# A change to a kernel

A Trainium2 kernel in Tile. Each change is traced through the code before it is run; then its result is given, and at the end why.

## The inputs

From the reference program:

~~~python
D_MODEL = 1024
BATCH = 1
SEQ = 1024
DEPTH = 1
DEC_BATCH = 1
DEC_SEQ = 64
PAST_LEN = 512
CHUNK = 64
N_HEADS_A = 16
N_KV_A = 4
HEAD_DIM_A = 64
GROUP_A = N_HEADS_A // N_KV_A
WINDOW = 128
WINDOW_CHUNKS = WINDOW // CHUNK
BAND = (WINDOW_CHUNKS + 1) * CHUNK
ROT_DIM = HEAD_DIM_A // 4
ROPE_THETA = 500000.0
WIDTH_A = N_HEADS_A * HEAD_DIM_A
KV_WIDTH_A = N_KV_A * HEAD_DIM_A
N_HEADS_B = 8
HEAD_DK_B = 128
HEAD_DV_B = 128
CONV_W = 4
QK_WIDTH_B = N_HEADS_B * HEAD_DK_B
WIDTH_B = N_HEADS_B * HEAD_DV_B
CONV_CH = 2 * QK_WIDTH_B + WIDTH_B
SPLITS = (WIDTH_A, KV_WIDTH_A, KV_WIDTH_A, WIDTH_A, CONV_CH, N_HEADS_B, N_HEADS_B, WIDTH_B, D_MODEL, D_MODEL)
D_IN = sum(SPLITS)
ALPHA = (2.0 * DEPTH) ** 0.25
BETA_INIT = (8.0 * DEPTH) ** -0.25
LN_EPS = 1e-5
RMS_EPS = 1e-6
L2_EPS = 1e-6
NEG_INF = -1e30
kernel_name = "hybrid_swa_sink_gated_deltanet_stream_step"
_first_inputs = setup_inputs
_narrow_inputs = setup_inputs
~~~

The reference program's inputs, by name, type and shape:

~~~text
x_prompt: float32 [1, 1024, 1024]
x_sample: float32 [1, 64, 1024]
cache_attn_k: float32 [1, 128, 4, 64]
cache_attn_v: float32 [1, 128, 4, 64]
state_conv: float32 [1, 3, 3072]
state_delta: float32 [1, 8, 128, 128]
w_in: float32 [1024, 8720]
attn_sinks: float32 [16]
conv_w: float32 [4, 3072]
a_log: float32 [8]
dt_bias: float32 [8]
delta_norm_w: float32 [128]
w_o_attn: float32 [1024, 1024]
w_o_delta: float32 [1024, 1024]
w_out: float32 [1024, 1024]
ln_g: float32 [1024]
ln_b: float32 [1024]
~~~

## The kernel

This version passes the check below. Parts that the changes do not touch are left out, as marked.

~~~python
import itertools
from contextlib import ExitStack, contextmanager, nullcontext
import numpy as np
import concourse.bacc as bacc
import concourse.bass as bass
import concourse.tile as tile
from concourse import mybir
from concourse.bass_utils import run_bass_kernel_spmd
F32 = mybir.dt.float32
F32R = mybir.dt.float32r
I32 = mybir.dt.int32
U8 = mybir.dt.uint8
AF = mybir.ActivationFunctionType
ALU = mybir.AluOpType
AX = mybir.AxisListType
PSUM = bass.MemoryType.PSUM
DRAM = bass.MemoryType.DRAM
D = 1024
SEQ = 1024
DEC = 64
NT = SEQ + DEC
KT = 8
PAST = 512
CH = 64
NCH = SEQ // CH + 1
NPAIR = 4
ALPHA = 2.0 ** 0.25
LN_EPS = 1e-5
RMS_EPS = 1e-6
L2_EPS = 1e-6
GROUPS = ((0, 384), (384, 384), (768, 320))
PBW = 8 * NT
EARLY, LATE, LATER = (0, 1, 2, 3, 4, 5, 6, 7), (2, 3, 4, 5, 6, 7, 0, 1), (4, 5, 6, 7, 0, 1, 2, 3)
KW = SEQ + 128 + DEC
HN = NT // 4
QUARTERS = tuple((i * HN, HN) for i in range(4))
SWAPMASK = [i + 8 if i % 16 < 8 else i - 8 for i in range(32)]
KSWAPMASK = [i + 8 if i < 8 else i - 8 if i < 16 else i for i in range(32)]
HS = (slice(0, 64), slice(64, 128))
SHORT = 2310
BLOCKS = (70000, 76000, 52000, 79000)
NORM = 11984
STEP = (2200, 2100, 1450)
PROD = 3672
UNIT = 8797
EDGE = False
READY = (4, 6)
GATES = (0, 1, 1, 0)
CGROUPS = ((0, 4), (4, 4), (8, 4), (12, 4), (16, 1))
class Build:
    def __init__(self, nc, tc, I, O):
        self.nc, self.tc, self.I, self.O = nc, tc, I, O
        self.n = 0
        self.order = EARLY
        self.hp = 0
        self.wn = 0
    def nm(self, s):
        self.n += 1
        return f"{s}_{self.n}"
    @contextmanager
    def urgent(self):
        tc = self.tc
        p = tc.cur_priority
        tc.cur_priority = self.hp
        yield
        self.hp = tc.cur_priority
        tc.cur_priority = p
    def t(self, pool, shape, tag, dt=F32, bufs=None):
        kw = {} if bufs is None else {"bufs": bufs}
        return pool.tile(shape, dt, tag=tag, name=self.nm(tag), **kw)
    def ps(self, shape=(128, 512)):
        return self.bgp.tile([128, 512], F32, tag="bg", name=self.nm("bg"), bufs=5)
    def pjt(self):
        return self.pjp.tile([128, 512], F32, tag="pj", name=self.nm("pj"), bufs=3)
    def split(self, hi, lo, raw, pin=False):
        i = self.nc.scalar.activation(hi, raw, AF.Copy)
        if pin:
            self.tc.keep_in_program_order(i)
        self.nc.vector.tensor_tensor(lo, raw, hi.bitcast(F32), ALU.subtract)
    def rsqrt(self, out, a, tag, w):
        nc = self.nc
        ti = self.t(self.tiny, [128, w], tag + "i", I32)
        tf = self.t(self.tiny, [128, w], tag + "f")
        m = out.shape[0]
        ti, tf = ti[:m], tf[:m]
        nc.vector.tensor_scalar(ti, a.bitcast(I32), 1, None, ALU.logical_shift_right)
        nc.vector.tensor_scalar(out.bitcast(I32), ti, -1.0, float(0x5F3759DF), ALU.mult, ALU.add)
        for _ in range(3):
            nc.vector.tensor_tensor(tf, out, out, ALU.mult)
            nc.vector.scalar_tensor_tensor(tf, tf, -0.5, a, ALU.mult, ALU.mult)
            nc.vector.scalar_tensor_tensor(out, tf, 1.5, out, ALU.add, ALU.mult)
    def mm(self, o, l, r, start=True, stop=True, skip=False):
        self.tc.keep_in_program_order(self.nc.tensor.matmul(o, l, r, start=start, stop=stop, skip_group_check=skip))
    def tr(self, o, x):
        self.tc.keep_in_program_order(self.nc.tensor.transpose(o, x, self.ident))
    def weave(self, chain, fill, scale=1.0):
        tc = self.tc
        need = 0
        base = tc.cur_priority
        lead, rest = base, base + 400_000
        for want in chain:
            lead = tc.cur_priority
            tc.cur_priority = rest
            need += want * scale
            while need > 0:
                n = next(fill, None)
                if n is None:
                    need = 0
                else:
                    need -= n
            rest = tc.cur_priority
            tc.cur_priority = lead
        tc.cur_priority = rest
    @staticmethod
    def drain(work):
        for _ in work:
            pass
    def weights(self, parts=1, also=None):
        nc = self.nc
        with self.urgent():
            raw = self.t(self.wp, [128, KT, 128], "wraw", bufs=2)
            hi = self.t(self.wp, [128, KT, 128], "whi", F32R, bufs=2)
            lo = self.t(self.wp, [128, KT, 128], "wlo", F32R, bufs=2)
            for i in range(parts):
                k = slice(i * KT // parts, (i + 1) * KT // parts)
                nc.sync.dma_start(raw[:, k], self.I["w_tiles"][self.wn][:, k])
                if also:
                    also(i)
            for i in range(parts):
                k = slice(i * KT // parts, (i + 1) * KT // parts)
                self.split(hi[:, k], lo[:, k], raw[:, k])
            self.wn += 1
        return hi, lo
    def mm3(self, ps, hi, lo, kt, a, n, first, last):
        xk = self.ring[kt]
        self.mm(ps, hi[:, kt, :], xk[:, 0, a : a + n], first, False)
        yield n
        self.mm(ps, hi[:, kt, :], xk[:, 1, a : a + n], False, False)
        yield n
        self.mm(ps, lo[:, kt, :], xk[:, 0, a : a + n], False, last)
        yield n
    def project(self, evac, edge=False, w=None, soon=False):
        hi, lo = w or self.weights()
        pss = [None] * 3
        if edge:
            for g, (a, n) in enumerate(GROUPS):
                pss[g] = self.ps() if bool(w) == EDGE else self.pjt()
            for i, kt in enumerate(self.order):
                for g, (a, n) in enumerate(GROUPS):
                    yield from self.mm3(pss[g][:, :n], hi, lo, kt, a, n, i == 0, i == KT - 1)
            with self.urgent():
                for g, (a, n) in enumerate(GROUPS):
                    evac(g, a, n, pss[g][:, :n])
        else:
            for g, (a, n) in enumerate(GROUPS):
                ps = self.pjt()
                for kt in range(KT):
                    yield from self.mm3(ps[:, :n], hi, lo, kt, a, n, kt == 0, kt == KT - 1)
                with self.urgent() if soon else nullcontext():
                    evac(g, a, n, ps[:, :n])
    def load_x(self):
        nc = self.nc
        raw = self.raw = [self.t(self.rp2, [128, NT], "ring2", bufs=12) for _ in range(KT)]
        self.ring = [self.t(self.rp, [128, 2, NT], "ring", F32R) for _ in range(KT)]
        self.w0 = []
        def load(k, a, n, q):
            q.dma_start(raw[k][:, a : a + n], self.I["xT"][k, :, a : a + n])
        with self.urgent():
            act = self.t(self.vb, [128, 8], "act")
            nc.gpsimd.memset(act[:, 0:1], 0.0)
            nc.scalar.activation(act[:, 0:1], act[:, 0:1], AF.Copy)
        for g, (a, n) in enumerate(GROUPS):
            def also(i):
                for k in (2 * i, 2 * i + 1):
                    load(k, a, n, nc.sync)
            if g < 2:
                self.w0.append(self.weights(4 if g == 0 else 2, also if g == 0 else None))
            with self.urgent():
                if g > 0:
                    for k in range(KT):
# ... lines 181 to 184 left out
    def fetch(self, src, raw, order=range(KT)):
        for kt in order:
            self.nc.sync.dma_start(raw[kt], src[kt])
    def refill(self, raw, src, order):
        self.order = order
        self.fetch(src, raw, [k for k in order if k < len(raw)])
        w = self.weights()
        raw = list(raw)
        while len(raw) < KT:
            raw.append(self.t(self.wp, [128, NT], "wraw", bufs=2))
            with self.urgent():
                self.fetch(src, raw, (len(raw) - 1,))
        self.reload(raw)
        return w
    def reload(self, raw):
        new = []
        for kt in self.order:
            with self.urgent():
                xk = self.t(self.rp, [128, 2, NT], "ring", F32R)
                self.split(xk[:, 0, :], xk[:, 1, :], raw[kt])
            new.append(xk)
        self.ring = [new[self.order.index(kt)] for kt in range(KT)]
    def consts(self):
        nc, I = self.nc, self.I
        cf = self.t(self.cp, [128, 2 * 128 + 2 * 64], "cf")
        nc.sync.dma_start(cf, I["cf"])
        c = lambda i: cf[:, i * 128 : (i + 1) * 128]
        self.ident, self.stru2 = c(0), c(1)
        self.later = self.t(self.cp, [128, 128], "later", F32R)
        nc.scalar.activation(self.later, self.stru2, AF.Copy)
        c = lambda i: cf[:, 256 + i * 64 : 256 + (i + 1) * 64]
        self.cmask, self.id64 = (c(i) for i in range(2))
        self.masks = self.t(self.cp, [128, 2, 32], "masks", U8)
        mf = self.t(self.vb, [128, 384], "rsh", bufs=2)[:, :64].rearrange("p (a b) -> p a b", a=2)
        nc.sync.dma_start(mf, I["masks"])
        nc.vector.tensor_copy(self.masks, mf)
        sm = self.t(self.cp, [128, 24 * 4 + 24 * 3 + 4 + 4 + 1 + 8 + 12], "sm")
        nc.sync.dma_start(sm, I["small"])
        self.convw = sm[:, 0:96].rearrange("p (t j) -> p t j", j=4)
        self.sconv = sm[:, 96:168].rearrange("p (t j) -> p t j", j=3)
        self.alog, self.dtb, self.dnw = sm[:, 168:172], sm[:, 172:176], sm[:, 176:177]
        self.sink = sm[:, 177:185].rearrange("p (g u) -> p g u", u=2)
        self.m4, self.m16, self.m32, self.m64 = sm[:, 185:189], sm[:, 189:191], sm[:, 191:195], sm[:, 195:197]
        self.nsink = self.t(self.cp, [128, 4, 2], "nsink")
        nc.vector.tensor_scalar(self.nsink, self.sink, -1.0, None, ALU.mult)
        self.ncv = self.t(self.cp, [128, 24, 2, 3], "ncv")
        self.cg = []
        for i in range(2):
            c = self.t(self.ws, [128, HN], "u", bufs=6)[:, :256]
            nc.sync.dma_start(c, I["cg"][:, i * 256 : i * 256 + 256])
            self.cg += [c[:, :128], c[:, 128:]]
    def sums_x(self):
        self.T = {}
        late, parts = [], []
        sub = lambda d, x, y: self.nc.gpsimd.tensor_tensor(d, x, y, ALU.subtract)
        for k in range(4):
            (b11, b12), (b21, b22) = (
                [x.rearrange("p (g h n) -> p h g n", g=2, h=2)[:, h] for h in range(2)] for x in (self.raw[k], self.raw[4 + k]))
            t3 = self.t(self.vb, [128, 2, HN], "t3")
            t4 = self.t(self.vb, [128, 2, HN], "t4", bufs=4)
            sub(t3, b22, b12)
            sub(b11, b12, b11)
            sub(b22, b22, b11)
            sub(t4, b21, b22)
            late.append(t4)
            yield
            for i, x in ((2, b22), (1, b11), (3, t3)):
                d = self.T[i, k] = self.t(self.rp2, [128, 2, 2, HN], "ring2", F32R, bufs=12)
                self.split(d[:, 0], d[:, 1], x, True)
            yield
        with self.urgent():
            self.place_last(late)
    def place_last(self, src):
        for k in range(4):
            d = self.ring[k].rearrange("p s (g h n) -> p s h g n", g=2, h=2)[:, :, 1]
            self.split(d[:, 0], d[:, 1], src[k])
    def restore_x(self):
        raws = []
        for j in range(2):
            raw = self.t(self.wp, [128, 2, 2, HN], "wraw", bufs=2)
            for k in range(2):
                src = self.I["xT"][2 * j + k].rearrange("p (g h n) -> p h g n", g=2, h=2)[:, 1]
                self.nc.sync.dma_start(raw[:, k], src)
            raws += [raw[:, 0], raw[:, 1]]
        with self.urgent():
            self.place_last(raws)
    def operand(self, name, k, g):
        if name[0] == "T" and name != "T4":
            d = self.T[int(name[1]), k]
            return d[:, 0, g], d[:, 1, g]
        kt, h = {"B11": (k, 0), "T4": (k, 1), "B21": (4 + k, 0), "B22": (4 + k, 1)}[name]
        c = slice((2 * g + h) * HN, (2 * g + h + 1) * HN)
        return self.ring[kt][:, 0, c], self.ring[kt][:, 1, c]
    def weights7(self):
        nc = self.nc
        out = []
        with self.urgent():
            raw = []
            for m in range(2):
                r = self.t(self.wp, [128, KT, 128], "wraw", bufs=2)
                nc.sync.dma_start(r, self.I["w_tiles"][self.wn + m])
                raw.append(r)
            self.wn += 2
            a11, a12, a21, a22 = (raw[m][:, 4 * k : 4 * k + 4] for m in range(2) for k in range(2))
            S = self.t(self.ws, [128, 2, 4, 128], "sums")
            s1, s2, s3, s4 = S[:, 0], S[:, 1], a21, a12
            sub = lambda d, x, y, op: nc.gpsimd.tensor_tensor(d, x, y, op)
            sub(s1, a21, a22, ALU.add)
            sub(s2, s1, a11, ALU.subtract)
            sub(s3, a11, a21, ALU.subtract)
            for i, x in enumerate((a11, a12, s2, s1, s3, a22, s4)):
                if i == 2:
                    sub(s4, a12, s2, ALU.subtract)
                pool, tag, bufs = ((self.wp, "whi", 2), (self.wp, "wlo", 2), (self.ws, "wx", 3))[(0, 1, 2, 0, 1, 2, 2)[i]]
                w = self.t(pool, [128, KT, 128], tag, F32R, bufs=bufs)
                self.split(w[:, :4], w[:, 4:], x)
                out.append((w[:, :4], w[:, 4:]))
        return out
    def product(self, ps, w, name, g, first, last):
        hi, lo = w
        for k in range(4):
            xh, xl = self.operand(name, k, g)
            for i, (l, r) in enumerate(((hi, xh), (hi, xl), (lo, xh))):
                self.mm(ps[:, :HN], l[:, k], r, first and k == 0 and i == 0, last and k == 3 and i == 2, True)
                yield HN
    def stream(self, jobs):
        nc = self.nc
        tail = None
        def keep(ps):
            u = self.t(self.ws, [128, HN], "u", bufs=6)
            with self.urgent():
                nc.scalar.activation(u, ps[:, :HN], AF.Copy)
            return u
        for wide, evac in jobs:
            W = self.weights7()
            for gs in ((0, 1),) if wide else ((0,), (1,)):
                cols = [(2 * g * HN, (2 * g + 1) * HN) for g in gs]
                bank = lambda: [self.ps() if i else self.pjt() for i in range(len(gs))]
                def both(banks, w, name, first, last, gs=gs, W=W):
                    for ps, g in zip(banks, gs):
                        yield from self.product(ps, W[w], name, g, first, last)
                A = bank()
# ... lines 327 to 330 left out
                B = bank()
                yield from both(B, 1, "B21", True, True)
                for ps, c, p in zip(B, cols, p1):
                    evac(0, c[0], ps[:, :HN], p)
                yield from both(A, 2, "T2", False, False)
                u2 = [keep(ps) for ps in A]
                C = bank()
# ... lines 338 to 340 left out
                for ps, c, u in zip(C, cols, u3):
                    evac(1, c[1], ps[:, :HN], u)
                def rest(evac=evac, both=both, cols=cols, A=A, C=C, u2=u2):
                    yield from both(A, 5, "T4", False, True)
                    for ps, c in zip(A, cols):
                        evac(1, c[0], ps[:, :HN], None)
                    yield from both(C, 6, "B22", False, True)
                    for ps, c, u in zip(C, cols, u2):
                        evac(0, c[1], ps[:, :HN], u)
                tail = rest()
        yield from tail
    def land(self, dst, ps, add):
        with self.urgent():
            if add is None:
                self.nc.scalar.activation(dst, ps, AF.Copy)
            else:
                self.nc.vector.tensor_tensor(dst, ps, add, ALU.add)
    def vab(self):
        nc, I = self.nc, self.I
        wt = []
        for k in (0, 4):
            wr = self.t(self.wp, [128, 4, 272], "wraw", bufs=2)
            parts = [self.t(pool, [128, 4, 272], tag, F32R, bufs=b)
                     for pool, tag, b in (((self.ws, "wx", 3), (self.ws, "wx", 3)) if k == 0 else ((self.ws, "wx", 3), (self.vb, "wt", 1)))]
            with self.urgent():
                nc.sync.dma_start(wr, I["w_vab"][k : k + 4].rearrange("k p c -> p k c"))
                self.split(*parts, wr)
            wt.append(parts)
        hi, lo = ([wt[kt // 4][s][:, kt % 4] for kt in range(KT)] for s in range(2))
        self.V = self.t(self.ap, [128, 9, 256], "V")
        abt = self.t(self.ap, [128, 9, 16], "abt")
        with self.urgent():
            rest = self.rest(self.t(self.wp, [128, KT, 128], "whi", F32R, bufs=2), self.ring)
        nc.vector.memset(abt, 0.0)
        for t in range(9):
            m = 128 if t < 8 else 64
            ps = self.pjt()
            o = ps[:m, :272]
            for kt in range(KT):
                if t < 8:
                    xh, xl = (self.ring[kt][:, s, t * 128 : t * 128 + m] for s in (0, 1))
                    self.mm(o, xh, hi[kt], kt == 0, False)
                    self.mm(o, xl, hi[kt], False, False)
                    self.mm(o, xh, lo[kt], False, kt == KT - 1)
                else:
                    self.mm(ps[:, :272], rest[:, kt], hi[kt], kt == 0, False)
                    self.mm(ps[:, :272], rest[:, kt], lo[kt], False, kt == KT - 1)
            with self.urgent():
                nc.scalar.activation(self.V[:m, t, :], ps[:m, :256], AF.Copy)
                nc.scalar.activation(abt[:m, t, :], ps[:m, 256:272], AF.Copy)
        with self.urgent():
            for dst, c in ((self.V, slice(0, 256)), (abt, slice(256, 272))):
                nc.vector.tensor_tensor(dst[:m, 8, :], ps[64:128, c], dst[:m, 8, :], ALU.add)
        return abt
    def plain(self, abt):
        nc = self.nc
        work = self.early()
        sums = self.sums_x()
        self.weave(self.gates(abt), work)
        for _ in sums:
            for _ in range(18):
                next(work, None)
        self.drain(work)
    def early(self):
        nc = self.nc
        for t in range(2):
            def ev(g, a, n, ps):
                th = self.t(self.vb, [128, 384], ("rraw", "rsh")[g % 2], bufs=2)[:, :n]
                nc.scalar.activation(th, ps, AF.Tanh, scale=0.5)
                nc.vector.scalar_tensor_tensor(th, th, 1.0, ps, ALU.add, ALU.mult)
                nc.sync.dma_start(self.zA[t, :, a : a + n], th)
            yield from self.project(ev, soon=True)
    def gates(self, abt):
        nc = self.nc
        swap, tri2, onelo, onehi = self.cg
        yield 24 * 384
        sw = self.ps()
        self.mm(sw[:, :144], swap, abt.rearrange("p t c -> p (t c)"))
        sw = sw[:, :144].rearrange("p (t c) -> p t c", c=16)
        scr = self.t(self.vb, [128, 384], "scr")
        gb = scr[:, 0:144].rearrange("p (t c) -> p t c", c=8)
        g4 = gb.rearrange("p (t two) c -> p t two c", two=2)
        nc.vector.tensor_copy(g4[0:64, :, 0, :], abt[0:64, :, 0:8])
        nc.vector.tensor_copy(g4[64:128, :, 0, :], sw[64:128, :, 8:16])
        nc.vector.tensor_copy(g4[0:64, :, 1, :], sw[0:64, :, 0:8])
        nc.vector.tensor_copy(g4[64:128, :, 1, :], abt[64:128, :, 8:16])
        gbr = gb.rearrange("p c k -> p k c")
        W = [128, 4, NCH]
        a, aa, ex = (scr[:, 144 + 68 * i : 212 + 68 * i].rearrange("p (k c) -> p k c", c=NCH) for i in range(3))
        g = a
        nc.vector.tensor_tensor(a, gbr[:, 0:4, :NCH], self.dtb[:, :, None].to_broadcast(W), ALU.add)
        nc.scalar.activation(aa, a, AF.Abs)
        nc.scalar.activation(ex, aa, AF.Exp, scale=-1.0)
        nc.scalar.activation(aa, ex, AF.Ln, bias=1.0)
        nc.vector.scalar_tensor_tensor(g, a, 0.0, aa, ALU.max, ALU.add)
        ea = scr[:, 348:352]
        nc.scalar.activation(ea, self.alog, AF.Exp)
        nc.vector.tensor_scalar(ea, ea, -1.0, None, ALU.mult)
        nc.vector.tensor_tensor(g, g, ea[:, :, None].to_broadcast(W), ALU.mult)
        self.ghi, self.glo = (self.t(self.cp, W, s, F32R) for s in ("ghi", "glo"))
        self.split(self.ghi, self.glo, g)
        be = self.t(self.cp, W, "beta")
        nc.scalar.activation(be, gbr[:, 4:8, :NCH], AF.Exp, scale=-1.0)
        nc.vector.tensor_scalar(be, be, 1.0, None, ALU.add)
        nc.vector.reciprocal(be, be)
        self.beta = be
        gf = g.rearrange("p a c -> p (a c)")
        yield 24 * 384
        ps = self.ps()
        cols = 4 * NCH
        for i, m in enumerate((tri2, self.stru2, onelo, onehi)):
            self.mm(ps[:, i * cols : (i + 1) * cols], m, gf)
        dec = self.t(self.cp, [128, 4, 4, NCH], "dec")
        nc.scalar.activation(dec.rearrange("p a b c -> p (a b c)"), ps[:, : 4 * cols], AF.Exp)
        self.egc, self.kd, egl0, egl1 = (dec[:, i] for i in range(4))
        self.egl = (egl0, egl1)
        self.negc = self.t(self.cp, W, "negc")
        nc.vector.tensor_scalar(self.negc, self.egc, -1.0, None, ALU.mult)
        self.egs = self.t(self.cp, W, "egs")
        for h in range(2):
            nc.vector.tensor_copy(self.egs[HS[h]], self.egc[HS[1 - h]])
    def rope(self, raw, sh, a, n, swap):
        nc = self.nc
        nc.vector.stream_shuffle(sh, raw, swap)
        nc.vector.tensor_tensor(raw, raw, self.cosT[:, a : a + n], ALU.mult)
        nc.vector.tensor_tensor(sh, sh, self.sinT[:, a : a + n], ALU.mult)
    def load_rope(self, pool, name):
        cs = self.t(pool, [128, 2, NT], "cs")
        self.nc.sync.dma_start(cs, self.I[name])
        self.cosT, self.sinT = cs[:, 0], cs[:, 1]
    def branch_a_keys(self):
        nc, I = self.nc, self.I
        self.load_rope(self.vb, "rope")
        def put(gp, src, dst):
            n = src.shape[-1]
            for s, part in enumerate(self.key_parts(src)):
                for hf in range(2):
                    nc.sync.dma_start(self.k_d[gp, :, 2 * s + hf, dst : dst + n], part[HS[hf]].bitcast(F32))
        for g, (a, n) in enumerate(GROUPS):
            for gp in range(2):
                ps = self.ps()[:, :n]
                for kt in range(KT):
                    self.drain(self.mm3(ps, *self.w0[gp], kt, a, n, kt == 0, kt == KT - 1))
                raw, sh = (self.t(self.vb, [128, 384], x, bufs=2)[:, :n] for x in ("rraw", "rsh"))
                nc.scalar.activation(raw, ps, AF.Copy)
                self.rope(raw, sh, a, n, KSWAPMASK)
                nc.vector.tensor_tensor(raw, raw, sh, ALU.add)
                w = min(n, SEQ - a)
                put(gp, raw[:, :w], a)
                if g == 2:
                    put(gp, raw[:, w:], SEQ + 128)
                    nc.sync.dma_start(self.O["o_nkp"][:, gp], raw[:, w - 128 : w])
                    nc.sync.dma_start(self.O["o_nks"][:, gp, 64:128], raw[:, w:])
        ck = self.t(self.vb, [128, 384], "rraw", bufs=2)[:, :256].rearrange("p (g n) -> p g n", g=2)
        nc.sync.dma_start(ck, I["cache_k"])
        for gp in range(2):
            put(gp, ck[:, gp], SEQ)
        nc.sync.dma_start(self.O["o_nks"][:, :, 0:64], ck[:, :, 64:128])
    def key_parts(self, src):
        n = src.shape[-1]
        parts = [self.t(self.vb, [128, 384], x, F32R, bufs=2)[:, :n] for x in ("khi", "klo")]
        self.split(*parts, src)
        return parts
    def load_keys(self, gp, c0, n):
        k = self.t(self.at, [128, 2, 2, 256], "keys", F32R, bufs=2)
        for half in HS:
            src = self.k_d[gp, :, :, c0 : c0 + n]
            self.nc.sync.dma_start(k[half].rearrange("p s h x -> p (s h) x")[:, :, :n].bitcast(F32), src)
        return k
    def front(self):
        nc = self.nc
        self.done = False
        def query(j):
            held = {}
            def ev(m, a, ps, add):
                g, h = divmod(a // HN, 2)
                first = (m, g) not in held
                if first:
                    held[m, g] = self.t(self.rq, [128, 2, 2 * HN], "qsp", F32R, bufs=4)
                q = held[m, g]
                parts = [q[:, s, h * HN : (h + 1) * HN] for s in range(2)]
                if j > 0 and add is None:
                    with self.urgent():
                        self.split(*parts, ps)
                else:
                    raw = self.t(self.rq, [128, HN], "rraw", bufs=4)
                    self.land(raw, ps, add)
                    if j == 0:
                        sh = self.t(self.rq, [128, HN], "rsh", bufs=2)
                        self.rope(raw, sh, a, HN, SWAPMASK)
                        nc.vector.tensor_tensor(raw, raw, sh, ALU.add)
                    self.split(*parts, raw)
                if not first:
                    for s in range(2):
                        dst = self.qd[s, 128 * j : 128 * j + 128].rearrange("p (c m i) -> p c m i", m=2, i=CH)[:, :, m]
                        w, c = q[:, s].bitcast(F32), 0 if g == 0 else 32
                        nc.sync.dma_start(dst[:, 9 * g : 9 * g + 8], w[:, c : c + 512].rearrange("p (c i) -> p c i", i=CH))
                        nc.sync.dma_start(dst[:, 8, c : c + 32], w[:, 512 - 16 * c : 544 - 16 * c])
            return ev
        def gate(dst, t, silu):
            def ev(m, a, ps, add):
                src = ps
                if add is not None:
                    src = self.t(self.gsp, [128, HN], "gs", bufs=5)
                    self.land(src, ps, add)
                th = self.t(self.gsp, [128, HN], "gs", bufs=5)
                with self.urgent():
                    nc.scalar.activation(th, src, AF.Tanh, scale=0.5)
                    if silu:
                        nc.vector.scalar_tensor_tensor(th, th, 1.0, src, ALU.add, ALU.mult)
                nc.sync.dma_start(dst[t + m, :, a : a + HN], th)
            return ev
        def jobs():
            yield True, query(0)
            yield True, gate(self.zA, 2, True)
            for j in range(1, 4):
                yield True, query(j)
            yield True, gate(self.zA, 4, True)
            yield True, gate(self.zA, 6, True)
            self.done = True
            for i in range(0, 16 - sum(GATES), 2):
                yield False, gate((self.gA, self.gB)[i // 8], i % 8, False)
        work = self.stream(jobs())
        while not self.done:
# ... lines 565 to 568 left out
    def gate_project(self, tiles):
        nc = self.nc
        for i in tiles:
            dst = (self.gA, self.gB)[i // 8]
            def ev(g, a, n, ps):
                th = self.t(self.mp, [128, 384], "gt", bufs=4)
                nc.scalar.activation(th[:, :n], ps, AF.Tanh, scale=0.5)
                nc.sync.dma_start(dst[i % 8, :, a : a + n], th[:, :n])
            yield from self.project(ev)
    def scores(self, cp, gp, u):
# ... lines 579 to 609 left out
        nc.vector.scalar_tensor_tensor(nm[:, :, :nb], mx[:, :, :nb], -0.125, ns, ALU.mult, ALU.min)
        nc.vector.tensor_tensor(es[:, :, :nb], nm[:, :, :nb], ns, ALU.subtract)
        nc.scalar.activation(es[:, :, :nb], es[:, :, :nb], AF.Exp)
        P = self.t(self.at, [128, 2, 384], "P", bufs=3)
# ... lines 614 to 624 left out
    def flip(self, cp, P):
        nc = self.nc
        PT = self.t(self.at, [128, 3, 2, 128], "PT", bufs=2)
        if cp == 0:
            parts = [(1, 128, 64), (2, 256, 128)]
        elif cp == 8:
            parts = [(0, 0, 128), (1, 128, 64)]
        else:
            parts = [(0, 0, 128), (1, 128, 128), (2, 256, 128)]
        for hf in range(2):
            ps = self.ps()
            for j, c0, w in parts:
                self.tr(ps[:w, j * 128 : (j + 1) * 128], P[:, hf, c0 : c0 + w])
            ev = nc.vector.tensor_copy if hf else nc.scalar.copy
            if 0 < cp < 8:
                ev(PT[:, :, hf, :], ps[:, :384].rearrange("p (j m) -> p j m", m=128))
            else:
                for j, c0, w in parts:
                    ev(PT[:w, j, hf, :], ps[:w, j * 128 : (j + 1) * 128])
        return PT
    def values(self, cp, gp, u, PT, o):
# ... lines 646 to 655 left out
        work = [(p is not full, b, i == 0, i == len(tl) - 1, hf, v, p, j)
                for b, tl in enumerate(terms) for i, (v, p, j) in enumerate(sorted(tl, key=lambda x: x[1] is not full)) for hf in range(2)]
        for _, b, first, last, hf, v, p, j in sorted(work, key=lambda x: x[:2]):
            g = 2 * gp + hf
            self.mm(o[b][HS[hf], 128 * u : 128 * u + 128], v[p, g * 64 : g * 64 + 64], PT[p, j, hf], first, last)
    def attention(self):
# ... lines 662 to 667 left out
        for i in range(len(units) + 3):
            if i > 2:
# ... lines 670 to 672 left out
                if u == 0:
                    o = [self.ps() for _ in range(n)]
                    z = self.t(self.at, [128, 4, 128], "z", bufs=2)[:, :, : 64 * n]
                    nc.sync.dma_start(z, self.zA[4 * gp : 4 * gp + 4, :, cols].rearrange("t p n -> p t n"))
                self.values(cp, gp, u, PT.pop(unit), o)
                if u == 1:
# ... lines 679 to 689 left out
    def pair_project(self, p, qkv):
        nc = self.nc
        self.order = LATER if p == 0 else EARLY
        for s in range(3):
            for h in range(2):
                ct = 8 * s + 2 * p + h
                prev = [None]
                def ev(g, a, n, ps, s=s, h=h, ct=ct, prev=prev):
                    pre = self.t(self.bp, [128, 390], "pre", bufs=2)
                    if g == 0:
                        nc.gpsimd.memset(pre[:, 0:3], 0.0)
                    else:
                        nc.gpsimd.tensor_copy(pre[:, 0:3], prev[0][:, 384:387])
                    if g < 2:
                        nc.scalar.activation(pre[:, 3 : 3 + n], ps, AF.Copy)
                        w = n
                    else:
                        nc.scalar.activation(pre[:, 3:259], ps[:, :256], AF.Copy)
                        nc.gpsimd.tensor_copy(pre[:, 259:262], self.sconv[:, ct, :])
                        nc.scalar.activation(pre[:, 262:326], ps[:, 256:320], AF.Copy)
                        w = 323
                        nc.gpsimd.tensor_copy(self.ncv[:, ct, 0, :], pre[:, 256:259])
                        nc.gpsimd.tensor_copy(self.ncv[:, ct, 1, :], pre[:, 323:326])
                    acc = self.t(self.bp, [128, 384], "acc", bufs=2)
                    th = self.t(self.mp, [128, 384], "gt", bufs=4)
                    cw = lambda j: self.convw[:, ct, j : j + 1]
                    nc.scalar.activation(acc[:, :w], pre[:, 0:w], AF.Copy, scale=cw(0))
                    for j in range(1, 4):
                        nc.vector.scalar_tensor_tensor(acc[:, :w], pre[:, j : j + w], cw(j), acc[:, :w], ALU.mult, ALU.add)
                    nc.scalar.activation(th[:, :w], acc[:, :w], AF.Tanh, scale=0.5)
                    for i, m in ((0, n),) if g < 2 else ((0, 256), (259, 64)):
                        c = (a + (i and 256)) // CH
                        cs = slice(c, c + m // CH)
                        o = qkv[1][:, cs, h] if s == 2 else qkv[0][:, cs, 4 * s + h + 1 - s]
                        v = lambda x: x[:, i : i + m].rearrange("p (c t) -> p c t", t=CH)
                        nc.vector.scalar_tensor_tensor(o, v(th), 1.0, v(acc), ALU.add, ALU.mult)
                        if s == 1:
                            nc.scalar.activation(qkv[0][:, cs, 3 * h], o, AF.Copy)
                    prev[0] = pre
                yield from self.project(ev, edge=p + s + h == 0, w=None if p + s + h else self.first)
                self.ready[p] += 1
    def zb_project(self, p):
        nc = self.nc
        for h in range(2):
            def ev(g, a, n, ps):
                th = self.t(self.mp, [128, 384], "gt", bufs=4)
                nc.scalar.activation(th[:, :n], ps, AF.Tanh, scale=0.5)
                nc.vector.scalar_tensor_tensor(th[:, :n], th[:, :n], 1.0, ps, ALU.add, ALU.mult)
                nc.sync.dma_start(self.zsd[2 * p + h, :, a : a + n], th[:, :n])
            last = p == NPAIR - 1
            yield from self.project(ev, edge=last and h == 1, soon=last)
    def logs(self, p, grp):
        c0, n = grp
        S = [128, n, 64]
        gm = []
        for g in (self.ghi, self.glo):
            t = self.t(self.bp, [128, 4, 64], "w1k", F32R, bufs=5)
            self.nc.gpsimd.tensor_tensor(t[:, :n], self.cmask[:, None, :].to_broadcast(S), g.bitcast(F32)[:, p, c0 : c0 + n, None].to_broadcast(S), ALU.mult)
            gm.append(t)
        return gm
    def decay(self, grp, gm):
        nc = self.nc
        n = grp[1]
        S = [128, n, 64]
        ps = self.ps()
        for i, t in enumerate(gm):
            self.mm(ps[:, : n * 64], self.later, t[:, :n].rearrange("p c i -> p (c i)"), i == 0, i == 1)
        dt = self.t(self.bp, [128, 4, 64], "w1k", bufs=5)
        nc.scalar.activation(dt[:, :n].rearrange("p c i -> p (c i)"), ps[:, : n * 64], AF.Exp)
        nc.gpsimd.tensor_tensor(dt[:, :n], dt[:, :n], self.cmask[:, None, :].to_broadcast(S), ALU.mult)
        return dt
    def products(self, grp, qkv, d, dt):
# ... lines 762 to 764 left out
        S = [128, n, 64]
# ... lines 766 to 776 left out
    def blocks(self, p, d):
        nc = self.nc
        MT = d["MT"]
        W = [128, NCH]
# ... lines 781 to 803 left out
        tf = w2()
        nc.gpsimd.memset(tf, 0.0)
        T = tf.rearrange("p (b i j) -> p b i j", b=2, j=16)
        for b in range(2):
            nc.gpsimd.memset(tf[:, 256 * b : 256 * b + 256 : 17], 1.0)
        tmp = w2().rearrange("p (b i j) -> p b i j", b=2, j=16)
        for i in range(1, 16):
# ... lines 811 to 819 left out
    def prep(self, p, grp, qkv, d, e):
# ... lines 821 to 824 left out
        MT = d["MT"]
        X, V = (self.t(self.bp, [128, 4, 32], s) for s in ("X", "V"))
        Y = self.t(self.bp, [128, 4, 32], "Y", bufs=2)
        U = self.t(self.bp, [128, 4, 128], "U", bufs=2)
        Q = [slice(32 * k, 32 * k + 32) for k in range(4)]
        def spread(dst, src, m, w):
            S = [128, n, m.shape[1], w]
            nc.gpsimd.tensor_tensor(dst[:, :n].rearrange("p c (b j) -> p c b j", j=w), src[:, :, None, :].to_broadcast(S),
                                    m[:, None, :, None].to_broadcast(S), ALU.mult)
        def mul(l, r, quads=(0, 1, 2, 3), shift=0):
            ps = self.ps()
            for i in range(n):
                for q in quads:
                    self.mm(ps[Q[q + shift], i * 32 : i * 32 + 32], l(q, i), r[Q[q], i, :])
            return ps[:, : n * 32].rearrange("p (c i) -> p c i", i=32)
        def turn(t):
            ps = self.ps()
            for i in range(n):
                self.tr(ps[:, i * 128 : (i + 1) * 128], t[:, c0 + i].rearrange("p h t -> p (h t)"))
            return ps[:, : n * 128].rearrange("p (c d) -> p c d", d=128)
        B = [128, n, 128]
# ... lines 846 to 850 left out
        yield SHORT
        y = mul(lambda q, i: MT[Q[q], c0 + i, 32 * (q % 2) : 32 * (q % 2) + 32], X)
        nc.scalar.activation(Y[:, :n], y, AF.Copy)
        yield SHORT
        zu = mul(lambda q, i: Y[Q[q], i, :], V)
        z = mul(lambda q, i: V[Q[q], i, :], Y)
        nc.vector.copy_predicated(X[:, :n], self.masks[:, 0, None, :].to_broadcast([128, n, 32]), z)
        nc.vector.copy_predicated(V[:, :n], self.masks[:, 1, None, :].to_broadcast([128, n, 32]), zu)
# ... lines 859 to 861 left out
        yield SHORT
        y = mul(lambda q, i: MT[Q[q], c0 + i, 32:64], X, (0, 2), 1)
        spread(U, V[:, :n], self.m32, 32)
        Y = self.t(self.bp, [128, 4, 32], "Y", bufs=2)
        for q in (1, 3):
            nc.scalar.activation(Y[Q[q], :n], y[Q[q]], AF.Copy)
        yield SHORT
        zu = mul(lambda q, i: Y[Q[q], i, :], V, (1, 3), -1)
        for q in (0, 2):
            nc.vector.tensor_copy(U[Q[q], :n, 32 * q + 32 : 32 * q + 64], zu[Q[q]])
# ... lines 872 to 877 left out
    def step(self, p, c, i, e, qkv, S, d, out):
        nc = self.nc
        qk = qkv[0]
        if S is not None:
# ... lines 882 to 885 left out
            R = self.t(self.bp, [128, 128], "R", bufs=2)
# ... lines 887 to 892 left out
        else:
            R = e["vs"][:, i]
# ... lines 895 to 919 left out
        nc.scalar.activation(junk, o, AF.Square, accum_out=d["sso"][:, c : c + 1])
        out.append(Sn)
        yield STEP[2]
    def ahead(self, p, qkv, d):
# ... lines 924 to 944 left out
    def steps(self, p, qkv, d):
# ... lines 946 to 949 left out
        for gi, (c0, n) in enumerate(CGROUPS):
# ... lines 951 to 953 left out
            for i in range(n):
                S = d["S0"] if gi == 4 else out[-1]
# ... lines 956 to 987 left out
                nc.scalar.activation(on[:, i], q2[:, c].rearrange("p h t -> p (h t)"), AF.Copy, scale=ro[:, c : c + 1])
            yield SHORT
            ps = self.ps()
            for i in range(n):
                self.tr(ps[:, i * 128 : (i + 1) * 128], on[:, i])
            for h in range(2):
                o = zv[:, h].rearrange("p (c t) -> p c t", t=64)
                nc.vector.scalar_tensor_tensor(o, ps[:, : n * 128].rearrange("p (c h t) -> p h c t", h=2, t=64)[:, 1 - h],
                                               self.dnw, o, ALU.mult, ALU.mult)
            nc.scalar.dma_start(self.prodB[hc].rearrange("h p m -> p h m"), zv)
            yield SHORT
        self.normed += 1
    @staticmethod
    def both(a, b):
        a = iter(a)
        for w in b:
            yield from itertools.islice(a, 2)
            yield w
        yield from a
    def out_a(self, w):
        nc = self.nc
        for t in range(8):
            def ev(g, a, n, ps):
                tg = self.t(self.mp, [128, 384], "gt", bufs=4)
                nc.sync.dma_start(tg[:, :n], self.gA[t, :, a : a + n])
                nc.vector.scalar_tensor_tensor(tg[:, :n], tg[:, :n], 1.0, ps, ALU.add, ALU.mult)
                nc.sync.dma_start(self.hA[t, :, a : a + n], tg[:, :n])
            yield from self.project(ev, edge=t in (0, 7), w=None if t else w)
    def out_b(self, w):
        nc = self.nc
        self.h = self.t(self.pl, [128, KT, NT], "pl")
        self.wo = self.t(self.pl, [128, KT, D], "pl", F32R), self.t(self.fp, [128, KT, D], "wolo", F32R)
        for t in range(8):
            def ev(g, a, n, ps):
                tg = self.t(self.mp, [128, 384], "gt", bufs=4)
                ha = self.t(self.fp, [128, 384], "ha", bufs=2)
                nc.sync.dma_start(ha[:, :n], self.hA[t, :, a : a + n])
                nc.sync.dma_start(tg[:, :n], self.gB[t, :, a : a + n])
                nc.vector.scalar_tensor_tensor(tg[:, :n], tg[:, :n], 1.0, ps, ALU.add, ALU.mult)
                nc.vector.tensor_tensor(self.h[:, t, a : a + n], ha[:, :n], tg[:, :n], ALU.add)
            if t:
                for kt in (t - 1,) if t < 7 else (6, 7):
                    with self.urgent():
                        raw = self.t(self.wp, [128, D], "wraw", bufs=2)
                        nc.sync.dma_start(raw, self.I["w_out"][kt])
                        self.split(self.wo[0][:, kt], self.wo[1][:, kt], raw)
            yield from self.project(ev, edge=t in (0, 7), w=None if t else w)
    def final(self):
        nc, I = self.nc, self.I
        whi, wlo = self.wo
        new = []
        for kt in range(KT):
            with self.urgent():
                xk = self.t(self.rp, [128, 2, NT], "ring", F32R)
                for a, n in ((0, NT),) if kt < KT - 1 else GROUPS:
                    self.split(xk[:, 0, a : a + n], xk[:, 1, a : a + n], self.h[:, kt, a : a + n])
            new.append(xk)
        rest = self.rest(self.t(self.wp, [128, KT, 128], "wlo", F32R, bufs=2), new)
        lng = self.t(self.pl, [128, 2, D], "pl")
        nc.sync.dma_start(lng, I["ln"])
        for t in (0, 1, 2, 3, 8, 4, 5, 6, 7):
# ... lines 1049 to 1053 left out
            first, last, half = t == 0, t == 7, t == 8
            parts = ((0, 512), (512, 256), (768, 256)) if last else ((0, 512), (512, 512))
            np_ = len(parts)
            pss = [self.ps() if first else self.pjt() for _ in parts]
            order = [(kt, i) for kt in range(KT) for i in range(np_)] if first else [(kt, i) for i in range(np_) for kt in range(KT)]
            for kt, i in order:
                c0, w = parts[i]
                cs = slice(c0, c0 + w)
                hh, hl = (new[kt][:, s, t * 128 : t * 128 + m] for s in (0, 1))
# ... lines 1063 to 1076 left out
    def rest(self, dst, ring):
        for kt in range(KT):
            self.nc.gpsimd.tensor_copy(dst[:, kt].rearrange("p (s n) -> p s n", s=2), ring[kt][:, :, NT - 64 :].bitcast(F32))
        return dst
    def layer_norm(self, t, m, r, st, lng, cuts):
# ... lines 1082 to 1084 left out
        ti = self.t(self.tiny, [128, 1], "rli", I32, bufs=2)[:m]
        keep = self.tc.keep_in_program_order if cuts > 1 else lambda i: i
        cols = [slice(i * D // cuts, (i + 1) * D // cuts) for i in range(cuts)]
        var = mv[:, 1:2]
        def center():
            for c in cols:
                keep(nc.vector.scalar_tensor_tensor(r[:m, c], r[:m, c], mv[:, 0:1], lng[:m, 0, c], ALU.subtract, ALU.mult))
                yield
        work = center()
# ... lines 1094 to 1098 left out
        for _ in range(3):
# ... lines 1100 to 1103 left out
        self.drain(work)
        halves = [slice(i * D // 2, (i + 1) * D // 2) for i in range(2)]
        for i, c in enumerate(halves):
            keep(nc.vector.scalar_tensor_tensor(r[:m, c], r[:m, c], rs, lng[:m, 1, c], ALU.mult, ALU.add))
            if cuts > 1:
# ... lines 1109 to 1131 left out
    def run(self):
        tc = self.tc
        with ExitStack() as es:
            pool = lambda name, **kw: es.enter_context(tc.tile_pool(name=name, bufs=1, **kw))
            self.cp = pool("cp")
            self.tiny = pool("tiny")
            self.rp = es.enter_context(tc.tile_pool(name="rp", bufs=8))
# ... lines 1139 to 1142 left out
            self.prodA, self.prodB, self.gA, self.gB, self.zsd, self.hA, self.zA = (
                dp.tile([8, 128, NT], F32, tag=s, name=s) for s in ("prodA", "prodB", "gA_d", "gB_d", "zs_d", "hA_d", "zA_d"))
            self.k_d = dp.tile([2, 64, 4, KW], F32, tag="k_d", name="k_d")
            self.qd = dp.tile([2, 512, 2 * NT], F32, tag="q_d", name="q_d")
            self.hp = tc.cur_priority
            tc.cur_priority = self.hp + 1_000_000
            scope = lambda name: tc.tile_pool(name=name, bufs=1)
            with scope("ap") as self.ap:
                with scope("rp2") as self.rp2, scope("ws") as self.ws:
                    with scope("vb") as self.vb:
                        self.load_x()
                        self.consts()
# ... lines 1155 to 1165 left out
            with tc.tile_pool(name="mp", bufs=1) as self.mp:
                with tc.tile_pool(name="plb", bufs=2) as self.plb:
                    with tc.tile_pool(name="bp", bufs=1) as self.bp:
# ... lines 1169 to 1183 left out
                with tc.tile_pool(name="plc", bufs=2) as self.pl:
                    with tc.tile_pool(name="fp", bufs=1) as self.fp:
                        self.drain(self.out_b(w))
                        self.final()
OUTS = {
# ... lines 1189 to 1196 left out
def q_channels():
    t = []
    for gp in range(2):
        for i in range(4):
            t.append(np.concatenate([np.arange(64) + 64 * (4 * (2 * gp + hf) + i) for hf in range(2)]))
    return t
def query_pairs():
    heads = lambda m: [4 * (2 * gp + hf) + 2 * u + m for gp in range(2) for u in range(2) for hf in range(2)]
    pick = lambda m, a, b: np.concatenate([64 * h + np.arange(a, b) for h in heads(m)])
    rest = [pick(m, 16, 64).reshape(3, 128) for m in range(2)]
    return [[pick(m, 0, 16) for m in range(2)]] + [[rest[m][j] for m in range(2)] for j in range(3)]
def tables():
# ... lines 1209 to 1225 left out
    same = (i[:, None] // 64) == (i[None, :] // 64)
    f = lambda a: np.asarray(a, np.float32)
    ident = np.eye(128, dtype=np.float32)
    swap = f(i[:, None] == (i[None, :] + 64) % 128)
# ... lines 1230 to 1241 left out
def kernel(x_prompt, x_sample, cache_attn_k, cache_attn_v, state_conv, state_delta, w_in, attn_sinks, conv_w,
# ... lines 1243 to 1261 left out
    tiles = [lay(w[:, np.concatenate(cols)], len(cols))]
# ... lines 1263 to 1274 left out
    ck = a(cache_attn_k)[0].reshape(128, 2, 2, 64).transpose(2, 3, 1, 0).reshape(128, 2, 128)
# ... lines 1276 to 1293 left out
    I = {k: nc.dram_tensor(k, v.shape, mybir.dt.from_np(v.dtype), kind="ExternalInput").ap() for k, v in ins.items()}
    O = {k: nc.dram_tensor(k, s, F32, kind="ExternalOutput").ap() for k, s in OUTS.items()}
# ... lines 1296 to 1305 left out
~~~

## The check

Each version is built for the chip and then run in the instruction-level simulator with its race detector on. The run must end, and the outputs must be finite and agree with the reference within bounds. A version can fail by a data race, a semaphore race, a deadlock, NaN or inf, wrong values, a read of memory that it has not written, or a refusal by the build. The simulator fills memory that was never written with NaN and refuses most reads of bytes that still belong to an earlier tile. Tile gives a tile its slot at its first write; tiles of one tag take their slots in the order in which the code first writes them, while other ready work may be reordered; a deadlock over slots is found when the kernel is built.

## Change 1, to the kernel above

~~~diff
--- before.py
+++ after.py
@@ -234,26 +234,28 @@
             nc.sync.dma_start(c, I["cg"][:, i * 256 : i * 256 + 256])
             self.cg += [c[:, :128], c[:, 128:]]
     def sums_x(self):
+        halves = lambda k: [self.raw[k].rearrange("p (g h n) -> p h g n", g=2, h=2)[:, h] for h in range(2)]
+        sub = lambda d, x, y: self.nc.gpsimd.tensor_tensor(d, x, y, ALU.subtract)
+        self.late = []
+        with self.urgent():
+            for k in range(4):
+                (b11, b12), (b21, b22) = halves(k), halves(4 + k)
+                t4 = self.t(self.vb, [128, 2, HN], "t4", bufs=4)
+                sub(b11, b12, b11)
+                sub(b12, b22, b12)
+                sub(b22, b22, b11)
+                sub(t4, b21, b22)
+                self.late.append(t4)
+    def split_sums(self):
         self.T = {}
-        late, parts = [], []
-        sub = lambda d, x, y: self.nc.gpsimd.tensor_tensor(d, x, y, ALU.subtract)
         for k in range(4):
-            (b11, b12), (b21, b22) = (
-                [x.rearrange("p (g h n) -> p h g n", g=2, h=2)[:, h] for h in range(2)] for x in (self.raw[k], self.raw[4 + k]))
-            t3 = self.t(self.vb, [128, 2, HN], "t3")
-            t4 = self.t(self.vb, [128, 2, HN], "t4", bufs=4)
-            sub(t3, b22, b12)
-            sub(b11, b12, b11)
-            sub(b22, b22, b11)
-            sub(t4, b21, b22)
-            late.append(t4)
-            yield
-            for i, x in ((2, b22), (1, b11), (3, t3)):
+            (t1, t3), (_, t2) = ([self.raw[j].rearrange("p (g h n) -> p h g n", g=2, h=2)[:, h] for h in range(2)] for j in (k, 4 + k))
+            for i, x in ((2, t2), (1, t1), (3, t3)):
                 d = self.T[i, k] = self.t(self.rp2, [128, 2, 2, HN], "ring2", F32R, bufs=12)
                 self.split(d[:, 0], d[:, 1], x, True)
-            yield
+                yield
         with self.urgent():
-            self.place_last(late)
+            self.place_last(self.late)
     def place_last(self, src):
         for k in range(4):
             d = self.ring[k].rearrange("p s (g h n) -> p s h g n", g=2, h=2)[:, :, 1]
@@ -371,6 +373,7 @@
         abt = self.t(self.ap, [128, 9, 16], "abt")
         with self.urgent():
             rest = self.rest(self.t(self.wp, [128, KT, 128], "whi", F32R, bufs=2), self.ring)
+        self.sums_x()
         nc.vector.memset(abt, 0.0)
         for t in range(9):
             m = 128 if t < 8 else 64
@@ -395,10 +398,9 @@
     def plain(self, abt):
         nc = self.nc
         work = self.early()
-        sums = self.sums_x()
         self.weave(self.gates(abt), work)
-        for _ in sums:
-            for _ in range(18):
+        for _ in self.split_sums():
+            for _ in range(8):
                 next(work, None)
         self.drain(work)
     def early(self):
@@ -408,7 +410,7 @@
                 th = self.t(self.vb, [128, 384], ("rraw", "rsh")[g % 2], bufs=2)[:, :n]
                 nc.scalar.activation(th, ps, AF.Tanh, scale=0.5)
                 nc.vector.scalar_tensor_tensor(th, th, 1.0, ps, ALU.add, ALU.mult)
-                nc.sync.dma_start(self.zA[t, :, a : a + n], th)
+                nc.gpsimd.dma_start(self.zA[t, :, a : a + n], th)
             yield from self.project(ev, soon=True)
     def gates(self, abt):
         nc = self.nc
@@ -471,6 +473,8 @@
     def branch_a_keys(self):
         nc, I = self.nc, self.I
         self.load_rope(self.vb, "rope")
+        self.ck = self.t(self.vb, [128, 2, 128], "ck")
+        nc.sync.dma_start(self.ck, I["cache_k"])
         def put(gp, src, dst):
             n = src.shape[-1]
             for s, part in enumerate(self.key_parts(src)):
@@ -491,8 +495,7 @@
                     put(gp, raw[:, w:], SEQ + 128)
                     nc.sync.dma_start(self.O["o_nkp"][:, gp], raw[:, w - 128 : w])
                     nc.sync.dma_start(self.O["o_nks"][:, gp, 64:128], raw[:, w:])
-        ck = self.t(self.vb, [128, 384], "rraw", bufs=2)[:, :256].rearrange("p (g n) -> p g n", g=2)
-        nc.sync.dma_start(ck, I["cache_k"])
+        ck = self.ck
         for gp in range(2):
             put(gp, ck[:, gp], SEQ)
         nc.sync.dma_start(self.O["o_nks"][:, :, 0:64], ck[:, :, 64:128])
@@ -1009,7 +1012,7 @@
         for t in range(8):
             def ev(g, a, n, ps):
                 tg = self.t(self.mp, [128, 384], "gt", bufs=4)
-                nc.sync.dma_start(tg[:, :n], self.gA[t, :, a : a + n])
+                (nc.sync if t else nc.scalar).dma_start(tg[:, :n], self.gA[t, :, a : a + n])
                 nc.vector.scalar_tensor_tensor(tg[:, :n], tg[:, :n], 1.0, ps, ALU.add, ALU.mult)
                 nc.sync.dma_start(self.hA[t, :, a : a + n], tg[:, :n])
             yield from self.project(ev, edge=t in (0, 7), w=None if t else w)
~~~

### Trace

1. The diff, in order.
   - `sums_x`: now a plain function. It forms all sums under `urgent()`. The T3 sum goes in place into `b12` of `raw[k]`, tag `ring2`. Tag `t3` is removed and `t4` is kept with 4 buffers.
   - `split_sums`: a new generator. It makes `T[2,k]`, `T[1,k]`, `T[3,k]` in tag `ring2` (bufs=12), with one yield per T tile, then calls `place_last(self.late)`.
   - `vab`: calls `self.sums_x()` after `rest`.
   - `plain`: 8 pieces of `work` per yield, where it was 18.
   - `early`: the store to `zA` is issued from gpsimd.
   - `branch_a_keys`: the cached keys get their own tile `ck` in `vb`, loaded early.
   - `out_a`: the `gA` load for t = 0 is issued from scalar.

2. The arithmetic of `sums_x`. The old order was t3 = b22-b12, b11 = b12-b11, b22 = b22-b11, t4 = b21-b22. The new order is b11 = b12-b11, which reads the original b12; then b12 = b22-b12, which reads the original b22 and b12; then b22 = b22-b11 and t4 = b21-b22. All four values are the same. `split_sums` unpacks `raw[k]` as (t1, t3) and `raw[4+k]` as (_, t2), which matches b11, b12 and b22. The numbers are right. All operands are SBUF float32 and two-input, so GpSimd may take them.

3. Do the in-place sums destroy a `raw` that a later reader needs? `vab` and `branch_a_keys` read `self.ring` in their printed lines, not `raw`. The splits from raw into the ring are issued by `load_x`, before `vab` (part of `load_x` is left out). Tile tracks these accesses as write-after-read. No printed reader wants the old x after the call.

4. Does the fill finish before `place_last` overwrites the ring halves with h = 1? `early` has 2 tiles x 3 groups x 8 kt x 3 = 144 matmul yields. The weave asks for 24*384 twice. The first request takes the 24 pieces of group 0, the second the 24 of group 1 (both n = 384), so 48 are used and 96 remain. `split_sums` yields 4 x 3 = 12 times, and 12 x 8 = 96. The generator resumes into `place_last` after exactly the last matmul has been issued. Only the final evac is left for `drain`, and it reads PSUM. This closes with no slack.

5. Does tag `ring2` have enough slots? It has 12. `load_x` takes 8 for the raws: `for _ in range(KT)` with `bufs=12`. `split_sums` adds 12 T tiles, one per (i, k). A raw slot is released only after all accessors of that raw. A T tile is read through `operand` by `product` in `stream`, so none is free before that.
   - k = 0: 8 raws live, and T2, T1, T3 make 11. Then raw[0] and raw[4] are released, leaving 6 raws + 3 T = 9.
   - k = 1: three more make 12. raw[1] and raw[5] go, leaving 4 raws + 6 T = 10.
   - k = 2: T2 makes 11; its split was the last read of raw[6], leaving 10. T1 makes 11 and T3 makes 12. Then raw[2] goes, leaving raw[3], raw[7] + 9 T = 11.
   - k = 3: T2 makes 12; its split finishes raw[7], leaving 11. T1 makes 12: raw[3] + 11 T. T3 needs a 13th slot.

6. Can raw[3] be released before `T[3, 3]` is first written? The first write of `T[3, 3]` is the activation in `self.split(d[:, 0], d[:, 1], x, True)`, where x is `t3`, now the h = 1 half of `raw[3]`. The subtract that follows reads raw[3] too. So raw[3] has two pending reads in the very instructions that need the slot. The tile waits for its own source.

7. How did the passing version fit the same count? There x was the separate tile `t3` in `vb`. The last reader of raw[3] was the T1 split, so before `T[3, 3]` the live set was 11 T, and the new tile was the twelfth. It fitted exactly. The diff extends the life of raw[k] by one split, and only k = 3 has no spare slot for that.

8. Could an earlier T tile free a slot instead? Its accessors are matmuls of every job in `jobs()`, and `mm` keeps TensorE instructions in program order. Part of `stream` is left out, but `weights7` gives seven weight pairs per job and the printed products include `both(A, 2, "T2", ...)` for each. The last job's use of any T tile lies after the first job's products. T3 is part of that scheme, so T3's first-job matmul on k = 3 comes earlier and needs `T[3, 3]`. The T tiles of one tag are first written in code order. No release can come ahead. Reordering other ready work cannot help, because the count does not depend on timing.

9. Could raw[3] and the T tiles differ in size so that something else gives room? Raw is NT*4 = 4352 bytes; T is 2*2*272*4 = 4352 bytes. One slot each, and both have the tag `ring2` in `rp2`.

10. The remaining places. `ck` adds 1024 bytes to `vb` while `t3` drops 2176, so the pool shrinks. `ck` is written by its DMA before `put(gp, ck[:, gp], SEQ)` reads it, and the stored slice 64:128 is inside 128 columns. The `zA` store from gpsimd goes SBUF to DRAM with no cast; the Trainium skill's DMA page has plain copies legal there, and Tile places the waits for the later `zA` reads. The `gA` load from scalar is likewise a plain copy of float32. `self.late` holds four `t4` tiles in 4 slots, read by `place_last`, which precedes any reuse.

11. Weighing. Values, fill order, space and the moved DMAs all close. The `ring2` count does not: `T[3, 3]` needs a slot while 11 T tiles and raw[3] hold all 12, and raw[3] cannot go until `T[3, 3]` has been written. This holds on every schedule. The forecast is a slot deadlock, found when the kernel is built.

Verdict before the run: it deadlocks (chance of passing: 4 in 100).

### Result

The version deadlocked.

~~~text
DeadlockException: Deadlock detected!
Tile ring2_132_1032 (needed by I-1033, InstActivation from kernel.py::76) is waiting for a slot of tag 'ring2' of pool 'rp2' (bufs=12); all of that tag's slots are held by ring2_110_885, ring2_113_901, ring2_114_912, ring2_115_923, ring2_121_945, ring2_122_956, ring2_123_967, ring2_126_983, ring2_127_994, ring2_128_1005, ring2_131_1021, ring2_4_99.
Tile wraw_207_1564 (needed by I-1565, InstDMACopy from kernel.py::287) is waiting for a slot of tag 'wraw' of pool 'wp' (bufs=2); all of that tag's slots are held by wraw_169_1272, wraw_170_1274.
Tile wlo_176_1293 (needed by I-1294, InstActivation from kernel.py::76) is waiting for a slot of tag 'wlo' of pool 'wp' (bufs=2); all of that tag's slots are held by wlo_142_1085, wlo_173_1283.
Tile wx_177_1296 (needed by I-1297, InstActivation from kernel.py::76) is waiting for a slot of tag 'wx' of pool 'ws' (bufs=3); all of that tag's slots are held by wx_143_1088, wx_144_1091, wx_174_1287.
If the tiles on a line above must be live at the same time, raise bufs= for their tag or give some of them another tag.
  line 1299, in kernel: with tile.TileContext(nc) as tc:
~~~

## Trying a fix

Steps 5 to 7 found it: ring2_132_1032 is `T[3, 3]`, ring2_4_99 is `raw[3]`, its source, and the other eleven holders are earlier T tiles. The last T3 sum needs storage outside `ring2`; the vb slot `cs`, free after the key rope, supplies it.

~~~diff
--- before.py
+++ after.py
@@ -243,13 +243,15 @@
                 t4 = self.t(self.vb, [128, 2, HN], "t4", bufs=4)
                 sub(b11, b12, b11)
-                sub(b12, b22, b12)
+                t3 = b12 if k < 3 else self.t(self.vb, [128, 2, HN], "cs")
+                sub(t3, b22, b12)
                 sub(b22, b22, b11)
                 sub(t4, b21, b22)
                 self.late.append(t4)
+            self.last3 = t3
     def split_sums(self):
         self.T = {}
         for k in range(4):
             (t1, t3), (_, t2) = ([self.raw[j].rearrange("p (g h n) -> p h g n", g=2, h=2)[:, h] for h in range(2)] for j in (k, 4 + k))
-            for i, x in ((2, t2), (1, t1), (3, t3)):
+            for i, x in ((2, t2), (1, t1), (3, t3 if k < 3 else self.last3)):
                 d = self.T[i, k] = self.t(self.rp2, [128, 2, 2, HN], "ring2", F32R, bufs=12)
                 self.split(d[:, 0], d[:, 1], x, True)
~~~

`raw[3]` is now released by the T1 split, leaving 11 T tiles, and `T[3, 3]` takes the twelfth slot. Its 2176-byte source fits the 8704-byte `cs` slot, so vb does not grow. The risk is the left-out call order: `branch_a_keys` must precede `vab`, which is likely since `w0` holds the `whi` slots. The other three waits likely follow from the missing T tile. A pass is expected. Chance of passing: 86 in 100.

The patched version passed the check.

The pass confirms the recount and that `cs` is free in time, which the forecast inferred from the left-out call order; the patched version was not run on a chip. The patch cures the fault. It gives up the in-place sum for k = 3, whose write now waits for the last read of the key rope tables. A separate `t3` tile in `vb` is another place.

## Why change 1 failed

The deciding rule is the one the section on the check gives, and the message agrees with it: a tile takes its slot at its first write. A slot is held until its tile's accesses are done. A copy whose source is in the same full tag therefore cannot free a slot for its own destination.

Before the change, T3 lay in the `vb` tile `t3`, so the T1 split was the last reader of `raw[3]`.

On a chip. The build stops while the instructions are being ordered, so no program exists and nothing reaches a chip.

The trace in hindsight. The forecast before the run was right. Steps 5 and 6 decided it, and the message's list of holders agrees with their count. Step 5 counts one too many inside the trips k = 0 and k = 1: `raw[4 + k]` can go after the T2 split there too, so three more tiles need not make 11 and 12 at once. Its totals at the end of each trip, and its count at k = 3, stand. Steps 3 and 8 leaned partly on left-out lines of `load_x` and `stream`; the message confirms that all eleven T tiles were still held. The patched version passes with the same `ck` tile, gpsimd store, scalar load and 12 x 8 = 96 fill, so the run supports the closings of steps 4 and 10 on those points in the simulator.

To carry over. When a change makes a tile live longer, recount the live slots of its tag at each later first write, last trip included. Where a copy goes from that tile to a new tile of the same tag, count the source as still held.
